# A change to a kernel

A Trainium2 kernel in raw Bass. Each change is traced through the code before it is run; then its result is given, and at the end why.

## The inputs

From the reference program:

~~~python
D_MODEL = 1024
BATCH = 1
SEQ = 1024
DEPTH = 2
N_MIXERS = 2
EXPAND = 2
D_INNER = EXPAND * D_MODEL
POOL_WINDOWS = (2, 4, 8, 16)
N_POOL_GROUPS = len(POOL_WINDOWS)
POOL_GROUP_DIM = D_INNER // N_POOL_GROUPS
SB_HEADS = 16
SB_QK_DIM = 64
SB_V_DIM = D_INNER // SB_HEADS
SB_QK_WIDTH = SB_HEADS * SB_QK_DIM
Q_BLOCK = 128
RMS_EPS = 1e-6
N_POOL_LAYERS = (DEPTH + 1) // 2
N_SB_LAYERS = DEPTH // 2
DEPTH_2 = 1
CHUNK = 64
N_MIXERS_2 = 3
N_LAYERS_A = len(range(0, DEPTH_2, N_MIXERS_2))
N_LAYERS_B = len(range(1, DEPTH_2, N_MIXERS_2))
N_LAYERS_C = len(range(2, DEPTH_2, N_MIXERS_2))
D_FF = 4 * D_MODEL
CONV_W = 4
GDN_DK = 128
GDN_DV = 128
GDN_HEADS = D_MODEL // GDN_DK
GDN_QK = GDN_HEADS * GDN_DK
GDN_V = GDN_HEADS * GDN_DV
GDN_CONV_CH = 2 * GDN_QK + GDN_V
GDN_IN = GDN_CONV_CH + GDN_V + 2 * GDN_HEADS
S5_GROUP = 16
S5_GROUPS = D_MODEL // S5_GROUP
S5_STATE = 64
M2_INNER = 2 * D_MODEL
M2_HEAD_DIM = 64
M2_HEADS = M2_INNER // M2_HEAD_DIM
M2_GROUPS = 8
def setup_inputs(seed=0):
    out = dict(first_inputs(seed))
    for name, value in second_inputs(seed + 1).items():
        if name != "x":
            out[name + "_2"] = value
    return out
def setup_inputs(seed=0):
    import zlib
    import numpy as np
    out = dict(_drawn_inputs(seed))
    spreads = {}
    factors = {'pool_scale': 4.441,
     'norm_mix_g_2': 3.075,
     'norm_mlp_g_2': 11.326,
     'gdn_o_norm_g_2': 17.82,
     'final_norm_g_2': 7.672}
    for name, (base, spread) in spreads.items():
        noise = np.random.default_rng([zlib.crc32(name.encode()), seed]).standard_normal(out[name].shape)
        drawn = base * np.exp(spread * noise) if base else spread * noise
        out[name] = __import__('jax').numpy.asarray(drawn.astype(out[name].dtype))
    for name, factor in factors.items():
        out[name] = (out[name] * factor).astype(out[name].dtype)
    return out
~~~

## The kernel

This version passes the check below. Parts that the changes do not touch are left out, as marked.

~~~python
import concourse.bass as bass
from concourse import mybir
from concourse.alu_op_type import AluOpType as ALU
from contextlib import ExitStack, contextmanager
import numpy as np
F32, F32R = mybir.dt.float32, mybir.dt.float32r
ACT = mybir.ActivationFunctionType
P = 128
S, D, DI = 1024, 1024, 2048
HALF = 512
KC, TT = D // P, S // P
GROUPS, WINDOWS = 4, (2, 4, 8, 16)
PAD = max(WINDOWS)
EPS = 1e-6
class Tally:
    def __init__(self, start=0):
        self.base, self.n, self.turn, self.per = start, 0, None, 0
    def add(self, k=1):
        self.n += k
        return self.value()
    def value(self, ahead=0):
        v = self.base + self.n + ahead
        assert v > 0 or self.turn is None
        return v if self.turn is None else self.turn * self.per + v
    @property
    def fixed(self):
        return self.base + self.n
@contextmanager
def turns(engine, count, per_turn):
    with engine.Fori(0, count) as i:
        for tally, per in per_turn:
            assert tally.turn is None and tally.n == 0 or tally.turn is None
            tally.base, tally.n, tally.turn, tally.per = tally.base + tally.n, 0, i, per
        yield i
        for tally, per in per_turn:
            assert tally.n == per, (tally.n, per)
    for tally, per in per_turn:
        tally.base, tally.n, tally.turn, tally.per = tally.base + per * count, 0, None, 0
SB_HEADS, SB_QK = 16, 64
HEADS, TAPS, LEVELS = 8, 4, 7
LN_EXP = 'natural_log_exp_and_others'
def build(nc, t, out, upto=99, dump=None):
    ctx = ExitStack()
    with ctx:
        at = [16640]
        def place(name, shape, dt=F32, offset=None):
            size = int(np.prod(shape[1:])) * 4
            if offset is None:
                offset = at[0]
                at[0] += (size + 31) // 32 * 32
            assert offset + size <= 229344, (name, offset + size)
            return nc.alloc_sbuf_tensor_at(name, shape, dt, offset=offset)
        def sem(name):
            return ctx.enter_context(nc.semaphore(name))
# ... lines 55 to 59 left out
        ident = place("identity", [P, P])
        mean_of = place("mean_matrix", [P, P])
        eps_col = place("eps_column", [P, 2])
# ... lines 63 to 80 left out
        squares = [nc.alloc_sbuf_tensor_at(f"squares_{s}", [P, S], F32, offset=free0 + KC * S * 4 + s * S * 4) for s in range(2)]
# ... lines 82 to 98 left out
        xc = place("conv_in", [P, TAPS - 1 + S])
        qT, kT, vT, gT = (place(n, [P, S]) for n in ("q_conv", "k_conv", "v_conv", "delta_gate"))
        qn, kn, qd, Gb = (place(n, [P, TT, P]) for n in ("q_normed", "k_normed", "q_decayed", "log_decay_row"))
        vn, kd, Dm, QD, NT, X, XT, oT = (place(n, [P, TT, P]) for n in
            ("v_by_token", "k_to_chunk_end", "decay_matrix", "qk_decayed", "system_T", "inverse", "inverse_T", "o_T"))
# ... lines 104 to 111 stand in the diff
        abT = nc.alloc_sbuf_tensor_at("ab_T", [64, S], F32, offset=X.manual_sbuf_range[0])
        gT8 = nc.alloc_sbuf_tensor_at("g_T", [8, S], F32, offset=XT.manual_sbuf_range[0])
        GT8 = nc.alloc_sbuf_tensor_at("log_decay_T", [8, TT, P], F32, offset=oT.manual_sbuf_range[0])
        reset = nc.alloc_sbuf_tensor_at("chunk_reset", [8, TT, P], F32, offset=NT.manual_sbuf_range[0])
# ... lines 116 to 124 stand in the diff
        stream_dram = nc.dram_tensor("stream_dram", (P, KC, S), F32).ap()
        y_dram = nc.dram_tensor("mixed_dram", (P, 2 * KC, S), F32).ap()
        psum = ctx.enter_context(nc.psum_tensor("banks", [P, 8, HALF], F32))
        weights_landed = [sem(f"weights_landed_{s}") for s in range(2)]
        weights_hi, weights_lo = sem("weights_hi_done"), sem("weights_lo_done")
        bank_full, bank_free = sem("bank_full"), sem("bank_free")
        consts_landed, consts_made, dve_step = sem("consts_landed"), sem("consts_made"), sem("dve_step")
        x_landed = [sem(f"x_landed_{j}") for j in range(4)]
        stream_done, state_hi, state_lo, square_done = sem("stream_done"), sem("state_hi"), sem("state_lo"), sem("square_done")
        norm_pe, norm_dve, norm_act = sem("norm_pe"), sem("norm_dve"), sem("norm_act")
        gate_in, gate_silu = sem("gate_in"), sem("gate_silu")
        pooled_in, pooled_hi_done, pooled_lo_done = sem("pooled_in"), sem("pooled_hi_done"), sem("pooled_lo_done")
        y_in, y_hi_done, y_lo_done = sem("y_in"), sem("y_hi_done"), sem("y_lo_done")
        out_stored, stream_saved = sem("out_stored"), sem("stream_saved")
        stream_back = [sem(f"stream_back_{s}") for s in range(2)]
        y_early_back = sem("y_early_back")
        logits_made, logits_taken, logits_clamped, log_done = sem("logits_made"), sem("logits_taken"), sem("logits_clamped"), sem("log_done")
        sp_made, sp_masked, sp_hi_done, sp_lo_done = sem("sp_made"), sem("sp_masked"), sem("sp_hi_done"), sem("sp_lo_done")
        suffix_made, arg_made, a_made, a_masked = sem("suffix_made"), sem("arg_made"), sem("a_made"), sem("a_masked")
        a_hi_done, a_lo_done, step_done, o_taken = sem("a_hi_done"), sem("a_lo_done"), sem("step_done"), sem("o_taken")
        staged_in, qk_hi_done, qk_lo_done, v_hi_done, v_lo_done = sem("staged_in"), sem("qk_hi_done"), sem("qk_lo_done"), sem("v_hi_done"), sem("v_lo_done")
        sb_gate_in, sb_gate_silu, sb_y_made, y_saved, act_step = sem("sb_gate_in"), sem("sb_gate_silu"), sem("sb_y_made"), sem("y_saved"), sem("act_step")
        ab_landed = sem("ab_landed")
        PRE = {n: i + 1 for i, n in enumerate(["ones", "zeros", "ab0", "ab1", "ax", "cl", "sp", "decay", "g", "G", "Gn", "bn", "gl", "dl", "neg"])}
        PRA = {n: i + 1 for i, n in enumerate(["exp", "ln", "alog", "beta", "kdec", "cd", "eg"])}
        hacc_c = nc.alloc_sbuf_tensor_at("stream_third", [P, KC, S], F32, offset=free0 + HEADS * S * 4)
        squares_c = [nc.alloc_sbuf_tensor_at(f"squares_c_{s}", [P, S], F32, offset=free0 + (HEADS + KC + s) * S * 4) for s in range(2)]
        mask_begun, delta_room = sem("mask_begun"), sem("delta_room")
# ... lines 153 to 172 stand in the diff
        class Events:
            def __init__(self, engine, mine):
                self.engine, self.mine, self.head, self.prep, self.next = engine, mine, 0, 0, [0, 0]
            def at(self, who, name):
                kind = 0 if (who, 0) in EVENTS and name in EVENTS[who, 0][1] else 1
                s, names = EVENTS[who, kind]
                return s, (self.head + self.prep * kind) * len(names) + names.index(name) + 1
            def wait(self, who, name):
                self.engine.wait_ge(*self.at(who, name))
            def did(self, name, ins):
                kind = 0 if (self.mine, 0) in EVENTS and name in EVENTS[self.mine, 0][1] else 1
                s, names = EVENTS[self.mine, kind]
                assert names[self.next[kind] % len(names)] == name, (name, names[self.next[kind] % len(names)])
                self.next[kind] += 1
                ins.then_inc(s, 1)
        HOPS = 44
# ... lines 189 to 194 left out
        def cols(step):
# ... lines 196 to 359 left out
        def _(pool):
# ... lines 361 to 365 left out
            pool.affine_select(out=ident[:, :], in_=ident[:, :], compare_op=ALU.not_equal, fill=1.0, base=0,
                               pattern=[[-1, P]], channel_multiplier=1).then_inc(consts_made, 1)
# ... lines 368 to 372 left out
            pool.affine_select(out=steps_on[:, :, :], in_=steps_on[:, :, :], compare_op=ALU.is_ge, fill=0.0, base=0,
                               pattern=[[1, GROUPS], [-1, 4]], channel_multiplier=0).then_inc(consts_made, 1)
# ... lines 375 to 381 left out
            pool.affine_select(out=scratch_keep[:, :], in_=scratch_keep[:, :], compare_op=ALU.is_ge, fill=0.0, base=0,
                               pattern=[[-1, P]], channel_multiplier=1).then_inc(consts_made, 1)
            pool.affine_select(out=scratch_rest[:, :], in_=scratch_rest[:, :], compare_op=ALU.is_gt, fill=0.0, base=0,
                               pattern=[[1, P]], channel_multiplier=-1).then_inc(consts_made, 1)
# ... lines 386 to 429 left out
                pair()
            pair()
            pair(last=True)
# ... lines 433 to 443 stand in the diff
                w = 1 << l
# ... lines 445 to 468 stand in the diff
            st_lo, sq, nd = Tally(), Tally(), Tally()
            ph, yh = Tally(), Tally()
            def gemm(kc, cols, rhs, ready=None):
# ... lines 472 to 474 left out
                for m in range(cols):
                    for h in range(2):
                        bank = half.fixed % 4
                        pe.wait_ge(bank_free, half.value(1))
# ... lines 479 to 505 left out
            for c in range(TT):
                if c % 2 == 0:
                    pe.wait_ge(x_landed[c // 2], 16)
                for kh in range(2):
                    bank = half.fixed % 4
# ... lines 511 to 528 left out
            def gemm_part(part_tile, h, k0, k1, rhs):
                slot, bank = part_tile % 2, half.fixed % 2
# ... lines 531 to 588 left out
            def pair(b, last=False):
                base = tile.fixed
# ... lines 591 to 614 left out
            for part in range(4):
                base = tile.fixed
# ... lines 617 to 642 left out
            gemm2 = lambda: [gemm_part(tile.fixed - h, h, 0, KC, A) for h in range(2)]
            def ring_tile():
                base = tile.fixed
# ... lines 646 to 652 stand in the diff
            pe.wait_ge(pre_act, PRA["beta"])
            for c in range(TT):
                pe.transpose(psum[:, 4, c * 8:c * 8 + 8], GT8[:, c, :], ident[0:8, 0:8])
                last = pe.transpose(psum[:, 6, c * 8:c * 8 + 8], abT[32:40, c * P:c * P + P], ident[32:40, 32:40])
            last.then_inc(pre_pe, 1)
            pe.wait_ge(pre_dve, PRE["Gn"])
            pe.matmul(psum[:, 5, 0:64], last_row[:, :], Gn[:, :, :].rearrange("p h c -> p (h c)"), start=True, stop=True).then_inc(pre_pe, 1)
            ev = Events(pe, "pe")
            def hop(n, last_head):
                base = tile_at[0]
                for f, k in triples(n):
                    if not last_head:
                        gemm_part(base + f // 2, f % 2, k, k + 1, A)
# ... lines 666 to 703 stand in the diff
                ev.prep = 0
                n = 0
                ev.wait("dve", "NT")
                for l in range(LEVELS):
                    ev.wait("dve", f"X_{l - 1}") if l else ev.wait("act", "xi")
# ... lines 709 to 721 left out
                    if l == 3:
                        pe.wait_ge(silu_done, v_silu[0])
                        ev.did("turn_v", turn_all(lambda c: vT[:, c * P:c * P + P], 2))
                    hop(n, last_head); n += 1
                ev.wait("dve", f"X_{LEVELS - 1}")
                ev.did(f"T{LEVELS - 1}", turn_all(lambda c: X[:, c, :], 6))
                ev.wait("act", f"XT{LEVELS - 1}")
                ev.wait("act", "vn")
                ev.wait("pool", "st0")
                ev.prep = 1
                for c in range(TT):
                    ob = psum[:, 2 + c // 4, (c % 4) * P:(c % 4) * P + P]
                    if c:
                        ev.wait("dve", f"St{c - 1}")
                    pe.matmul(psum[:, 4, 0:P], kn[:, c, :], St[:, :], start=True, stop=True)
                    ev.did(f"K{c}", pe.matmul(ob, St[:, :], qd[:, c, :], start=(c % 4 == 0), stop=False, skip_group_check=True)); hop(n, last_head); n += 1
                    ev.wait("dve", f"R{c}")
                    ev.did(f"U{c}", pe.matmul(psum[:, 5, 0:P], XT[:, c, :], R[:, :], start=True, stop=True)); hop(n, last_head); n += 1
# ... lines 740 to 765 stand in the diff
                v_silu[0] = 4 * e + 3
                head(False)
            ev.head = HEADS - 1
# ... lines 769 to 785 left out
            for c in range(TT):
                for kh in range(2):
                    bank = half.fixed % 4
# ... lines 789 to 794 left out
        def _(act):
            tile, landed, halves = Tally(), [Tally(), Tally()], Tally()
# ... lines 797 to 880 left out
            def split_v(b, e, hs):
                st_in.n += 0
                for h in hs:
                    act.wait_ge(bank_full, halves.value(1))
                    bank = halves.fixed % 2
# ... lines 886 to 938 left out
            with turns(act, 4, [(tile, 2), (landed[0], 16), (landed[1], 16), (halves, 4), (yb[0], 16), (yb[1], 16)]) as i:
                for m in range(2):
# ... lines 941 to 943 left out
                    act.activation(B_hi[:, bass.ds(2 * i + m, 1), :].rearrange("p a n -> p (a n)"), y_stage[m][:, :], ACT.Copy).then_inc(y_split_hi, 1)
# ... lines 945 to 952 left out
            act.wait_ge(pre_dve, PRE["cl"])
            act.activation(sp8[:, :], sp8[:, :], ACT.Exp).then_inc(pre_act, 1)
            act.wait_ge(pre_act, PRA["exp"])
            act.activation(sp8[:, :], sp8[:, :], ACT.Ln, bias=1.0).then_inc(pre_act, 1)
# ... lines 957 to 965 stand in the diff
                halves.add(2)
                if part < 2:
                    silu((qT, kT)[part])
            act.preload_act_table_set(LN_EXP)
            act.wait_ge(pre_dve, PRE["dl"])
            act.activation(kdec_s[:, :, :], kdec_s[:, :, :], ACT.Exp).then_inc(pre_act, 1)
            act.activation(cd_s[:, :, :], glast[:, :, :], ACT.Exp).then_inc(pre_act, 1)
            act.activation(eg_s[:, :, :], Gn[:, :, :], ACT.Exp).then_inc(pre_act, 1)
            ev = Events(act, "act")
            rl = Tally()
            def copy3(dst, src):
                return act.activation(dst, src, ACT.Copy)
# ... lines 978 to 997 stand in the diff
                act.activation(A_hi[:, k, :], y_g[:, k, :], ACT.Copy).then_inc(yg_hi, 1)
            def head(last_head):
                ev.next[0] = 0
                def fill(n):
                    if n in (36, 37) and last_head:
                        for k in range(4 * (n - 36), min(4 * (n - 35), HEADS - 1)):
                            round_mixed(k)
                    if n == 4:
                        silu(vT)
                        act.preload_act_table_set(LN_EXP)
# ... lines 1008 to 1030 stand in the diff
                    fill(n); n += 1
                    fill(n); n += 1
                    if l == 3:
                        ev.wait("pe", "turn_v")
                        ev.did("vn", copy3(flat(vn), bl(2)))
                    ev.wait("pe", f"T{l}")
                    ev.did(f"XT{l}", copy3(flat(XT), bl(6)))
                for c in range(TT):
# ... lines 1039 to 1054 stand in the diff
            head(True)
            ev.wait("dve", "y2")
            round_mixed(HEADS - 1)
            with turns(act, 4, [(tile, 2), (landed[0], 16), (landed[1], 16), (halves, 4)]):
# ... lines 1059 to 1076 left out
        def _(dve):
# ... lines 1078 to 1088 left out
            def take():
                bank = half.fixed % 4
# ... lines 1091 to 1109 left out
            for c in range(TT):
                for kh in range(2):
                    src = take()
                    ins = dve.tensor_copy(hacc[:, 4 * kh:4 * kh + 4, c * P:c * P + P], src.rearrange("p (k n) -> p k n", k=4))
# ... lines 1114 to 1119 left out
            with turns(dve, GROUPS, [(step, 4 * 6), (tile, 14), (half, 56), (gs, 4), (phd, 4), (yhd, 4)]) as g:
                for s in range(14):
                    split_weights()
                    if s < 4:
                        for h in range(2):
                            src = take()
                            ins = dve.tensor_tensor(xb[:, PAD + h * HALF:PAD + h * HALF + HALF], src, inv[:, h * HALF:h * HALF + HALF], ALU.mult)
# ... lines 1127 to 1316 left out
            for grp in range(2):
                with turns(dve, 4, [(tile, 2), (half, 4)] + [(ysh, 2), (back[0], 16), (back[1], 16)] * (grp == 0)) as i:
                    for m in range(2):
                        split_weights()
                        if grp == 0:
                            dve.wait_ge(y_split_hi, ysh.add())
                            one = lambda x: x[:, bass.ds(2 * i + m, 1), :].rearrange("p a n -> p (a n)")
                            dve.tensor_tensor(one(B_lo), y_stage[m][:, :], one(B_hi).bitcast(F32), ALU.subtract).then_inc(y_split_lo, 1)
                            dve.wait_ge(stream_back[m], back[m].add(16))
                        for h in range(2):
                            src = take()
                            dst = hacc_o[:, bass.ds(2 * i + m, 1), h * HALF:h * HALF + HALF].rearrange("p a n -> p (a n)")
# ... lines 1329 to 1347 left out
            def did(name, ins):
                pre[0] += 1
                assert PRE[name] == pre[0], name
                ins.then_inc(pre_dve, 1)
# ... lines 1352 to 1357 left out
            for h in range(2):
                src = take2()
                hs = slice(h * HALF, h * HALF + HALF)
                ins = dve.tensor_tensor(abT[:, hs], src[0:64, :], inv[0:64, hs], ALU.mult)
                ins.then_inc(bank_free, 1)
            dve.wait_ge(bank_free, half.value(4))
            dve.sem_inc(pre_dve, 2)
# ... lines 1365 to 1369 left out
            dve.wait_ge(pre_act, PRA["ln"])
# ... lines 1371 to 1375 left out
            after("g")
            did("G", dve.tensor_tensor_scan(GT8[:, :, :].rearrange("h c n -> h (c n)"), reset[:, :, :].rearrange("h c n -> h (c n)"), gT8[:, :], 0.0, ALU.mult, ALU.add))
            slo = Tally()
            cst = Tally()
            def evac(h):
                src = take2()
                dve.tensor_tensor(xc[:, TAPS - 1 + h * HALF:TAPS - 1 + (h + 1) * HALF], src, inv[:, h * HALF:(h + 1) * HALF], ALU.mult).then_inc(bank_free, 1)
            def tap(dst, i, which):
                w = conv_w[:, i, which]
                if i == 0:
                    dve.wait_ge(bank_free, half.value(4))
                    dve.tensor_scalar(dst[:, :], xc[:, 0:S], w, None, ALU.mult).then_inc(conv_step, 1)
                else:
                    dve.wait_ge(conv_step, cst.value())
                    ins = dve.scalar_tensor_tensor(out=dst[:, :], in0=xc[:, i:i + S], scalar=w, in1=dst[:, :], op0=ALU.mult, op1=ALU.add)
# ... lines 1391 to 1397 stand in the diff
                    if part < 2 or h == 0:
                        evac(h)
                if part < 2:
                    for i in range(TAPS):
                        tap((qT, kT)[part], i, slice(part * HEADS, part * HEADS + 1))
                    dve.wait_ge(silu_in, part + 1)
            dve.wait_ge(pre_pe, 1)
            pg = lambda b: psum[:, b, 0:64].rearrange("p (c h) -> p h c", h=8)
            did("Gn", dve.tensor_copy(Gn[:, :, :], pg(4)))
            did("bn", dve.tensor_copy(bn[:, :, :], pg(6)))
            dve.wait_ge(pre_pe, 2)
            did("gl", dve.tensor_copy(glast[:, :, :].rearrange("p h c -> p (h c)"), psum[:, 5, 0:64]))
            after("gl")
            did("dl", dve.tensor_tensor(kdec_s[:, :, :], glast[:, :, :], Gn[:, :, :], ALU.subtract))
            dve.wait_ge(pre_act, PRA["eg"])
# ... lines 1413 to 1450 stand in the diff
            def head(last_head, e):
                ev.next[0] = 0
                col = lambda x, c: x[:, one(e), c:c + 1].rearrange("p a b -> p (a b)")
                def fill(n):
                    if n == 0:
                        evac(1)
                    if n < TAPS:
                        tap(vT, n, one(e + 2 * HEADS))
                        if n == TAPS - 1:
                            dve.wait_ge(silu_in, si.add())
                    if n == 4 or n in (13, 24, 35) and not last_head:
                        split_weights()
                    if n in (28, 34):
                        h = (n - 28) // 6
                        src = take2()
                        dve.tensor_tensor(gT[:, h * HALF:(h + 1) * HALF], src, inv[:, h * HALF:(h + 1) * HALF], ALU.mult).then_inc(bank_free, 1)
                        if h == 1:
                            dve.wait_ge(bank_free, half.value(4))
                            dve.sem_inc(silu_in, 1)
                            si.add()
                    if last_head:
# ... lines 1472 to 1492 stand in the diff
                    w = 1 << l
                    ev.wait("pe", f"P{l}")
                    ev.did(f"P1_{l}", dve.tensor_tensor(P1[:, :, :], psum[:, 4, :].rearrange("p (c n) -> p c n", n=64),
# ... lines 1496 to 1502 left out
                for c in range(TT):
                    ev.wait("pe", f"K{c}")
                    ev.wait("act", "vn")
# ... lines 1506 to 1509 left out
                    fill(n); n += 1
                    ev.wait("pe", f"S{c}")
                    ev.did(f"St{c}", dve.scalar_tensor_tensor(out=St[:, :], in0=St[:, :], scalar=col(cd_s, c), in1=psum[:, 6, 0:P], op0=ALU.mult, op1=ALU.add))
# ... lines 1513 to 1546 stand in the diff
            head(True, HEADS - 1)
            for k in range(5, HEADS):
                rest_mixed(k)
            def add_to(hacc, m, h):
                src = take()
                dst = hacc[:, m, h * HALF:h * HALF + HALF] if not isinstance(m, tuple) else hacc[:, m[0], h * HALF:h * HALF + HALF].rearrange("p a n -> p (a n)")
                dve.tensor_tensor(dst, dst, src, ALU.add).then_inc(bank_free, 1)
# ... lines 1554 to 1559 left out
            dve.wait_ge(bank_free, half.value(4))
            dve.sem_inc(stream_done, 1)
            finish(4, hacc_c)
            for k in range(KC):
                ins = dve.tensor_copy(hacc_o[:, k, :], hacc_c[:, k, :])
# ... lines 1565 to 1619 left out
~~~

## The check

Each version is built for the chip and then run in the instruction-level simulator with its race detector on. The run must end, and the outputs must be finite and agree with the reference within bounds. A version can fail by a data race, a semaphore race, a deadlock, NaN or inf, wrong values, a read of memory that it has not written, or a refusal by the build. The simulator fills memory that was never written with NaN and refuses most reads of bytes that still belong to an earlier tile.

## Change 1, to the kernel above

~~~diff
--- before.py
+++ after.py
@@ -104,8 +104,6 @@
         Db = place("decay_times_beta", [P, TT, P])
         P1 = place("inverse_step", [P, TT, P // 2])
         St, R, vw = (place(n, [P, P]) for n in ("delta_state", "delta_residual", "delta_v_new"))
-        nrm = place("head_norms", [P, 3, 2 * TT])
-        nrm_o = place("output_norms", [P, 3, TT])
         lmask = place("level_masks", [P, LEVELS, P // 2])
         Gn, bn, glast, kdec_s, cd_s, eg_s = (place(n, [P, HEADS, TT]) for n in
             ("log_decay_by_token", "beta_by_token", "log_decay_chunk_end", "decay_to_end", "chunk_decay", "minus_decay_by_token"))
@@ -116,9 +114,9 @@
         sp8 = nc.alloc_sbuf_tensor_at("softplus_T", [8, S], F32, offset=QD.manual_sbuf_range[0])
         conv_w = place("conv_taps", [P, TAPS, 3 * HEADS])
         o_gain = place("o_norm_gain", [P, 1])
+        taps = place("conv_taps_of_head", [P, TAPS, 2])
         head_par = place("head_parameters", [8, 4])
         last_row = place("last_row_ones", [P, P])
-        one_col, dv_col = place("one_column", [P, 1]), place("mean_dv_column", [P, 1])
         g_dram = nc.dram_tensor("log_decay_dram", (HEADS, S), F32).ap()
         scratch_keep = nc.alloc_sbuf_tensor_at("suffix_matrix_f32", [P, P], F32, offset=free0)
         scratch_rest = nc.alloc_sbuf_tensor_at("rest_matrix_f32", [P, P], F32, offset=free0 + 512)
@@ -153,20 +151,21 @@
         y_back = [sem(f"y_back_{s}") for s in range(2)]
         y_split_hi, y_split_lo = sem("y_split_hi"), sem("y_split_lo")
         d_pe, d_dve, d_act, d_pool = sem("delta_products"), sem("delta_vector"), sem("delta_scalar"), sem("delta_masked")
+        taps_ready, conv_begun, conv_pool, conv_done = sem("taps_ready"), sem("conv_begun"), sem("conv_pool"), sem("conv_done")
         p_pe, p_dve, p_act, p_pool = sem("prep_products"), sem("prep_vector"), sem("prep_scalar"), sem("prep_masked")
         row_landed, conv_free, silu_in, silu_done, conv_step = sem("row_landed"), sem("conv_free"), sem("silu_in"), sem("silu_done"), sem("conv_step")
         pre_pe, pre_dve, pre_act, pre_pool, g_saved = sem("pre_products"), sem("pre_vector"), sem("pre_scalar"), sem("pre_pool"), sem("g_saved")
         c_consts, rescaled, relu_in, relu_hi, relu_lo, out_copied = sem("delta_consts_landed"), sem("rescaled"), sem("relu_in"), sem("relu_hi"), sem("relu_lo"), sem("out_copied")
         yg_hi, yg_lo = sem("delta_y_hi"), sem("delta_y_lo")
-        PE_PREP = ["sums", "spread", "turn_k", "scores"]
-        DVE_PREP = ["dsub", "dmin", "Db", "var", "qn", "kn", "qd", "kdec", "QD", "NT"]
-        ACT_PREP = ["expD", "expG", "sqq", "sqk", "ln", "rs", "xi"]
-        POOL_PREP = ["maskD", "st0"]
+        PE_PREP = ["q_sum0", "q_sum1", "k_sum0", "k_sum1", "turn_k", "scores_k", "scores"]
+        DVE_PREP = ["qn", "kn", "qd", "kdec", "NT", "QD"]
+        ACT_PREP = ["expD", "expG", "sqq", "q_ln0", "q_ln1", "q_root", "sqk", "k_ln0", "k_ln1", "k_root", "xi"]
+        POOL_PREP = ["dsub", "maskD", "Db", "st0"]
         PE_MAIN = (["P0", "P1", "T0", "Q1", "P2", "T1", "Q2", "P3", "T2", "Q3", "turn_v"]
                    + [f"{x}{l - (x == 'T')}" for l in range(4, LEVELS) for x in "PTQ"] + [f"T{LEVELS - 1}"]
-                   + [f"{x}{c}" for c in range(TT) for x in "KUS"] + ["osums", "ospread"])
+                   + [f"{x}{c}" for c in range(TT) for x in "KUS"] + ["osums"])
         DVE_MAIN = ([f"{x}{l}" for l in range(LEVELS) for x in ("P1_", "X_")]
-                    + [f"{x}{c}" for c in range(TT) for x in ("R", "vw", "St")] + ["oT", "ovar", "y1", "y2"])
+                    + [f"{x}{c}" for c in range(TT) for x in ("R", "vw", "St")] + ["oT", "y1", "y2"])
         ACT_MAIN = ["XT0", "XT1", "XT2", "vn", "XT3", "XT4", "XT5", "XT6", "osq", "oln", "ors"]
         EVENTS = {("pe", 0): (d_pe, PE_MAIN), ("dve", 0): (d_dve, DVE_MAIN), ("act", 0): (d_act, ACT_MAIN),
                   ("pe", 1): (p_pe, PE_PREP), ("dve", 1): (p_dve, DVE_PREP), ("act", 1): (p_act, ACT_PREP), ("pool", 1): (p_pool, POOL_PREP)}
@@ -433,11 +432,9 @@
             pool.wait_ge(stream_saved, 32)
             pool.wait_ge(delta_room, 1)
             pool.memset(last_row[:, :], 1.0).then_inc(pre_pool, 1)
-            pool.memset(one_col[:, :], 1.0).then_inc(pre_pool, 1)
-            pool.memset(dv_col[:, :], 1.0 / P).then_inc(pre_pool, 1)
             pool.memset(xc[:, 0:TAPS - 1], 0.0).then_inc(pre_pool, 1)
             pool.memset(lmask[:, :, :], 1.0).then_inc(pre_pool, 1)
-            pool.wait_ge(pre_pool, 5)
+            pool.wait_ge(pre_pool, 3)
             pool.affine_select(out=last_row[:, :], in_=last_row[:, :], compare_op=ALU.is_ge, fill=0.0, base=-(P - 1),
                                pattern=[[0, P]], channel_multiplier=1).then_inc(pre_pool, 1)
             for l in range(LEVELS):
@@ -445,24 +442,52 @@
                 v = lmask[:, l, :].rearrange("p (b w) -> p b w", w=w)
                 pool.affine_select(out=v, in_=v, compare_op=ALU.is_ge, fill=0.0, base=-w, pattern=[[-2 * w, P // (2 * w)], [0, w]],
                                    channel_multiplier=1).then_inc(pre_pool, 1)
-                pool.wait_ge(pre_pool, 7 + 2 * l)
+                pool.wait_ge(pre_pool, 5 + 2 * l)
                 pool.affine_select(out=v, in_=v, compare_op=ALU.is_ge, fill=0.0, base=2 * w - 1, pattern=[[2 * w, P // (2 * w)], [0, w]],
                                    channel_multiplier=-1).then_inc(pre_pool, 1)
             ev = Events(pool, "pool")
-            def prepare():
+            rw = Tally()
+            per_chunk = lambda x, f: x[:, slice(f, f + 1) if isinstance(f, int) else bass.ds(f, 1), :].rearrange("p a c -> p c a").to_broadcast([P, TT, P])
+            def decay_matrix(f):
+                pool.wait_ge(row_landed, rw.add(16))
+                pool.sem_inc(mask_begun, 1)
+                ev.did("dsub", pool.tensor_tensor(Dm[:, :, :], Gb[:, :, :], per_chunk(Gn, f), ALU.subtract))
+                ev.wait("pool", "dsub")
+                pool.sem_inc(mask_begun, 1)
+                ev.did("maskD", pool.affine_select(out=Dm[:, :, :], in_=Dm[:, :, :], compare_op=ALU.is_ge, fill=-1e5, base=0,
+                                                   pattern=[[0, TT], [1, P]], channel_multiplier=-1))
                 ev.wait("act", "expD")
                 pool.sem_inc(mask_begun, 1)
-                ev.did("maskD", pool.affine_select(out=Dm[:, :, :], in_=Dm[:, :, :], compare_op=ALU.is_ge, fill=0.0, base=0,
-                                                   pattern=[[0, TT], [1, P]], channel_multiplier=-1))
+                ev.did("Db", pool.tensor_tensor(Db[:, :, :], Dm[:, :, :], per_chunk(bn, f), ALU.mult))
+            def clear_state():
                 ev.wait("dve", "kn")
                 pool.sem_inc(mask_begun, 1)
                 ev.did("st0", pool.memset(St[:, :], 0.0))
-            pool.wait_ge(pre_pool, 6 + 2 * LEVELS)
-            prepare()
+            pool.wait_ge(pre_pool, 4 + 2 * LEVELS)
+            pool.wait_ge(pre_dve, PRE["bn"])
+            decay_matrix(0)
+            clear_state()
             ev.prep = 1
-            with turns(pool, HEADS - 1, []) as e:
+            begun, stepped = Tally(), Tally()
+            def convolve(dst, kind):
+                pool.wait_ge(conv_begun, begun.add())
+                for i in range(1, TAPS):
+                    if i > 1:
+                        pool.wait_ge(conv_pool, stepped.value())
+                    pool.sem_inc(mask_begun, 1)
+                    pool.scalar_tensor_tensor(out=dst[:, :], in0=xc[:, i:i + S], scalar=taps[:, i, kind:kind + 1], in1=dst[:, :],
+                                              op0=ALU.mult, op1=ALU.add).then_inc(conv_pool if i < TAPS - 1 else conv_done, 1)
+                    if i < TAPS - 1:
+                        stepped.add()
+            with turns(pool, HEADS - 1, [(begun, 2), (stepped, 4), (rw, 16)]) as e:
                 ev.head = e
-                prepare()
+                convolve(qT, 0)
+                ev.prep = 0
+                ev.wait("dve", "NT")
+                ev.prep = 1
+                decay_matrix(e + 1)
+                convolve(kT, 1)
+                clear_state()
         @block.tensor
         def _(pe):
             tile, half = Tally(), Tally()
@@ -646,7 +671,7 @@
                 for h in range(2):
                     gemm_part(base, h, 0, KC, A)
             ring_tile()
-            pe.wait_ge(pre_pool, 6 + 2 * LEVELS)
+            pe.wait_ge(pre_pool, 4 + 2 * LEVELS)
             for part in range(3):
                 ring_tile()
             pe.wait_ge(pre_dve, PRE["G"])
@@ -666,38 +691,31 @@
                     elif f // 2 == 2:
                         gemm_part(base, f % 2, k, k + 1, A)
             tile_at = [0]
-            def sums(n, srcs, col):
-                for i, src in enumerate(srcs):
-                    for c in range(TT):
-                        last = pe.matmul(psum[:, n, i * TT + c:i * TT + c + 1], src[:, c, :], col, start=(i == 0 and c == 0), stop=True, skip_group_check=True)
-                return last
-            def spread(banks, cols, src):
-                for i, bank in enumerate(banks):
-                    for c in range(TT):
-                        last = pe.matmul(psum[:, bank + c // 4, (c % 4) * P:(c % 4) * P + P], src[:, 2, cols[i] + c:cols[i] + c + 1].to_broadcast([P, P]),
-                                         ident[:, :], start=True, stop=True)
-                return last
             def turn_all(src, bank):
                 for c in range(TT):
                     last = pe.transpose(psum[:, bank + c // 4, (c % 4) * P:(c % 4) * P + P], src(c), ident[:, :])
                 return last
             def even(c, l):
                 return X[:, c, :].rearrange("p (b two w) -> p b two w", two=2, w=1 << l)[:, :, 0, :]
-            def norm_sums():
-                ev.wait("act", "sqk")
-                ev.did("sums", sums(7, (X, NT), one_col[:, :]))
-            def prepare_scores(n=None, osums=lambda: None, ospread=lambda: None):
-                fill = (lambda: None) if n is None else (lambda: (hop(n[0], False), n.append(n.pop() + 1)))
-                ev.wait("act", "rs")
-                ev.did("spread", spread((4, 6), (0, TT), nrm)); fill()
-                osums(); fill()
+            def norm_sum(which, h):
+                squares = (X, NT)["qk".index(which)]
+                if which == "k" and h == 0:
+                    ev.wait("act", "q_ln1")
+                ev.wait("act", f"{which}_ln0") if h else ev.wait("act", f"sq{which}")
+                ev.did(f"{which}_sum{h}", pe.matmul(psum[:, 7, :], mean_of[:, :], squares[:, 4 * h:4 * h + 4, :].rearrange("p c n -> p (c n)"), start=True, stop=True))
+            def prepare_scores(fill=lambda: None, osums=None):
+                if osums:
+                    osums()
+                fill()
                 ev.wait("dve", "kn")
                 ev.did("turn_k", turn_all(lambda c: kn[:, c, :], 2)); fill()
                 for c in range(TT):
-                    pe.matmul(psum[:, 4 + c // 4, (c % 4) * P:(c % 4) * P + P], kn[:, c, :], kn[:, c, :], start=True, stop=True)
+                    last = pe.matmul(psum[:, 4 + c // 4, (c % 4) * P:(c % 4) * P + P], kn[:, c, :], kn[:, c, :], start=True, stop=True)
+                ev.did("scores_k", last); fill()
+                ev.wait("act", "oln") if osums else ev.wait("act", "k_root")
+                for c in range(TT):
                     last = pe.matmul(psum[:, 6 + c // 4, (c % 4) * P:(c % 4) * P + P], kn[:, c, :], qn[:, c, :], start=True, stop=True)
                 ev.did("scores", last); fill()
-                ospread(); fill()
             def head(last_head):
                 ev.next[0] = 0
                 tile_at[0] = tile.fixed
@@ -740,26 +758,29 @@
                     ev.wait("dve", f"vw{c}")
                     pe.matmul(psum[:, 6, 0:P], kd[:, c, :], vw[:, :], start=True, stop=True)
                     ev.did(f"S{c}", pe.matmul(ob, vw[:, :], QD[:, c, :], start=False, stop=True, skip_group_check=True)); hop(n, last_head); n += 1
-                    if c == 5 and not last_head:
-                        norm_sums()
+                    if c in (2, 3, 5, 6) and not last_head:
+                        norm_sum("qk"[c > 4], (c - 2) % 3)
                 ev.wait("dve", f"St{TT - 1}")
                 def osums():
                     ev.wait("act", "osq")
-                    ev.did("osums", sums(2, (kd,), dv_col[:, :]))
-                    ev.wait("dve", "ovar")
-                def ospread():
-                    ev.wait("act", "ors")
-                    if not last_head:
-                        ev.wait("dve", "kdec")
-                    ev.did("ospread", spread((6 if last_head else 2,), (0,), nrm_o))
+                    for h in range(2):
+                        last = pe.matmul(psum[:, 6 + h, :], mean_of[:, :], vn[:, 4 * h:4 * h + 4, :].rearrange("p c n -> p (c n)"), start=True, stop=True)
+                    ev.did("osums", last)
                 if last_head:
                     osums()
-                    ospread()
                 else:
-                    prepare_scores([n], osums, ospread)
-                    hop(HOPS - 1, False)
+                    at_hop = [n]
+                    def fill():
+                        hop(at_hop[0], False)
+                        at_hop[0] += 1
+                    prepare_scores(fill, osums)
+                    fill()
+                    fill()
+                    assert at_hop[0] == HOPS
             v_silu, ygl = [0], Tally()
-            norm_sums()
+            for which in "qk":
+                for h in range(2):
+                    norm_sum(which, h)
             prepare_scores()
             with turns(pe, HEADS - 1, [(tile, 4), (half, 8)]) as e:
                 ev.head = e
@@ -957,9 +978,13 @@
             act.wait_ge(c_consts, 16 * 7)
             act.activation(head_par[:, 2:3], head_par[:, 0:1], ACT.Exp).then_inc(pre_act, 1)
             act.activation(abT[32:40, :], abT[32:40, :], ACT.Sigmoid).then_inc(pre_act, 1)
-            sl_in = Tally()
-            def silu(buf):
-                act.wait_ge(silu_in, sl_in.add())
+            sl_in, cd_in, sdn = Tally(), Tally(), Tally()
+            def silu(buf, convolved=False):
+                sdn.add()
+                if convolved:
+                    act.wait_ge(conv_done, cd_in.add())
+                else:
+                    act.wait_ge(silu_in, sl_in.add())
                 act.activation(buf[:, :], buf[:, :], ACT.Silu).then_inc(silu_done, 1)
             for part in range(3):
                 split_weights(halves.value())
@@ -978,20 +1003,25 @@
             flat = lambda x: x[:, :, :].rearrange("p c n -> p (c n)")
             bl = lambda b: psum[:, b:b + 2, :].rearrange("p b n -> p (b n)")
             def decays():
-                ev.wait("dve", "dmin")
+                ev.wait("pool", "maskD")
                 ev.did("expD", act.activation(Dm[:, :, :], Dm[:, :, :], ACT.Exp))
                 ev.did("expG", act.activation(Gb[:, :, :], Gb[:, :, :], ACT.Exp))
             def squares_q():
-                act.wait_ge(silu_done, sl_in.value())
+                act.wait_ge(silu_done, sdn.value())
                 ev.did("sqq", act.activation(flat(X), qT[:, :], ACT.Square))
             def squares_k():
-                act.wait_ge(silu_done, sl_in.value())
+                act.wait_ge(silu_done, sdn.value())
                 ev.did("sqk", act.activation(flat(NT), kT[:, :], ACT.Square))
-            def norm_roots():
-                ev.wait("dve", "var")
-                ev.did("ln", act.activation(nrm[:, 1, :], nrm[:, 0, :], ACT.Ln))
-                ev.wait("act", "ln")
-                ev.did("rs", act.activation(nrm[:, 2, :], nrm[:, 1, :], ACT.Exp, scale=-0.5))
+            def norm_roots(which):
+                squares = (X, NT)["qk".index(which)]
+                for h in range(2):
+                    ev.wait("pe", f"{which}_sum{h}")
+                    ev.did(f"{which}_ln{h}", act.activation(squares[:, 4 * h:4 * h + 4, :].rearrange("p c n -> p (c n)"), psum[:, 7, :], ACT.Ln,
+                                                            bias=eps_col[:, 0:1], scale=float(D)))
+                ev.wait("act", f"{which}_ln1")
+                ev.did(f"{which}_root", act.activation(flat(squares), flat(squares), ACT.Exp, scale=-0.5))
+            def begin_inverse():
+                ev.wait("dve", "qn")
                 idb = ident[:, :].rearrange("p (a n) -> p a n", a=1).to_broadcast([P, TT, P])
                 ev.did("xi", copy3(X[:, :, :], idb))
             def round_mixed(k):
@@ -1008,23 +1038,25 @@
                     if n == 35:
                         silu(gT)
                         act.preload_act_table_set(LN_EXP)
-                    if n == 2 or n in (13, 24, 35) and not last_head:
+                    if n == 2 or n in (13, 24, 34) and not last_head:
                         split_weights(halves.value())
                         halves.add(2)
                     if last_head:
                         return
                     if n == 17:
-                        silu(qT)
+                        silu(qT, True)
                         act.preload_act_table_set(LN_EXP)
                         decays()
                     if n == 20:
                         squares_q()
                     if n == 28:
-                        silu(kT)
+                        silu(kT, True)
                         act.preload_act_table_set(LN_EXP)
                         squares_k()
+                    if n == 26:
+                        norm_roots("q")
                     if n == 34:
-                        norm_roots()
+                        norm_roots("k")
                 ev.prep = 1
                 n = 0
                 for l in range(LEVELS):
@@ -1039,16 +1071,20 @@
                     for x in range(3):
                         fill(n); n += 1
                 ev.wait("dve", "oT")
-                ev.did("osq", act.activation(kd[:, :, :], oT[:, :, :], ACT.Square))
-                ev.wait("dve", "ovar")
-                ev.did("oln", act.activation(nrm_o[:, 1, :], nrm_o[:, 0, :], ACT.Ln))
+                ev.did("osq", act.activation(vn[:, :, :], oT[:, :, :], ACT.Square))
+                if not last_head:
+                    begin_inverse()
+                ev.wait("pe", "osums")
+                ev.did("oln", act.activation(flat(vn), bl(6), ACT.Ln, bias=eps_col[:, 0:1], scale=float(D // P)))
                 ev.wait("act", "oln")
-                ev.did("ors", act.activation(nrm_o[:, 2, :], nrm_o[:, 1, :], ACT.Exp, scale=-0.5))
+                ev.did("ors", act.activation(flat(vn), flat(vn), ACT.Exp, scale=-0.5))
             decays()
             squares_q()
+            norm_roots("q")
             squares_k()
-            norm_roots()
-            with turns(act, HEADS - 1, [(tile, 4), (landed[0], 32), (landed[1], 32), (halves, 8), (sl_in, 4)]) as e:
+            norm_roots("k")
+            begin_inverse()
+            with turns(act, HEADS - 1, [(tile, 4), (landed[0], 32), (landed[1], 32), (halves, 8), (sl_in, 2), (cd_in, 2), (sdn, 4)]) as e:
                 ev.head = e
                 head(False)
             ev.head = HEADS - 1
@@ -1391,7 +1427,7 @@
                     ins.then_inc(conv_step if i < TAPS - 1 else silu_in, 1)
                 if i < TAPS - 1:
                     cst.add()
-            dve.wait_ge(pre_pool, 6 + 2 * LEVELS)
+            dve.wait_ge(pre_pool, 4 + 2 * LEVELS)
             for part in range(3):
                 split_weights()
                 for h in range(2):
@@ -1413,38 +1449,29 @@
             did("neg", dve.tensor_scalar(eg_s[:, :, :], eg_s[:, :, :], -1.0, None, ALU.mult))
             after("neg")
             ev = Events(dve, "dve")
-            rw = Tally()
-            si = Tally(2)
+            si, sdn, cdn, tpr = Tally(2), Tally(2), Tally(), Tally()
             gsil = Tally()
             flat = lambda x: x[:, :, :].rearrange("p c n -> p (c n)")
             bl = lambda b: psum[:, b:b + 2, :].rearrange("p b n -> p (b n)")
             b3 = lambda b: psum[:, b:b + 2, :].rearrange("p b (c n) -> p (b c) n", n=P)
             one = lambda i: slice(i, i + 1) if isinstance(i, int) else bass.ds(i, 1)
             per_chunk = lambda x, f: x[:, one(f), :].rearrange("p a c -> p c a").to_broadcast([P, TT, P])
-            def decay_arg(f):
-                dve.wait_ge(row_landed, rw.add(16))
-                ev.did("dsub", dve.tensor_tensor(Dm[:, :, :], Gb[:, :, :], per_chunk(Gn, f), ALU.subtract))
-                ev.wait("dve", "dsub")
-                ev.did("dmin", dve.tensor_scalar(Dm[:, :, :], Dm[:, :, :], 0.0, None, ALU.min))
-            def decay_beta(f):
-                ev.wait("pool", "maskD")
-                ev.did("Db", dve.tensor_tensor(Db[:, :, :], Dm[:, :, :], per_chunk(bn, f), ALU.mult))
-            def variance():
-                ev.wait("pe", "sums")
-                ev.did("var", dve.tensor_scalar(nrm[:, 0, :], psum[:, 7, 0:2 * TT], EPS, None, ALU.add))
-            def prepare_qk(f, fill=lambda: None, between=lambda: None):
-                ev.wait("pe", "spread")
-                ev.did("qn", dve.scalar_tensor_tensor(out=flat(qn), in0=bl(4), scalar=float(P) ** -0.5, in1=qT[:, :], op0=ALU.mult, op1=ALU.mult)); fill()
-                between()
-                ev.did("kn", dve.tensor_tensor(flat(kn), bl(6), kT[:, :], ALU.mult)); fill()
+            def prepare_qk(f, fill=lambda: None, y1=lambda: None):
+                ev.wait("act", "q_root")
+                ev.did("qn", dve.scalar_tensor_tensor(out=flat(qn), in0=flat(X), scalar=float(P) ** -0.5, in1=qT[:, :], op0=ALU.mult, op1=ALU.mult)); fill()
+                ev.wait("act", "k_root")
+                ev.did("kn", dve.tensor_tensor(flat(kn), flat(NT), kT[:, :], ALU.mult)); fill()
                 ev.wait("act", "expG")
                 ev.wait("dve", "qn")
                 ev.did("qd", dve.tensor_tensor(flat(qd), flat(qn), flat(Gb), ALU.mult)); fill()
                 ev.wait("pe", "turn_k")
                 ev.did("kdec", dve.tensor_tensor(kd[:, :, :], b3(2), per_chunk(kdec_s, f), ALU.mult)); fill()
+                ev.wait("pe", "scores_k")
+                ev.wait("pool", "Db")
+                ev.did("NT", dve.tensor_tensor(flat(NT), bl(4), flat(Db), ALU.mult)); fill()
+                y1()
                 ev.wait("pe", "scores")
                 ev.did("QD", dve.tensor_tensor(flat(QD), bl(6), flat(Dm), ALU.mult))
-                ev.did("NT", dve.tensor_tensor(flat(NT), bl(4), flat(Db), ALU.mult)); fill()
             def rest_mixed(k):
                 dve.wait_ge(yg_hi, k + 1)
                 dve.tensor_tensor(A_lo[:, k, :], y_g[:, k, :], A_hi[:, k, :].bitcast(F32), ALU.subtract).then_inc(yg_lo, 1)
@@ -1472,21 +1499,21 @@
                         return
                     if n in (6, 12):
                         evac((n - 6) // 6)
-                    if n in (17, 23):
-                        evac((n - 17) // 6)
+                    if n in (18, 23):
+                        evac((n - 18) // 5)
                     if n == 39:
                         evac(0)
-                    if n == 14:
-                        decay_arg(e + 1)
-                    if n == 21:
-                        decay_beta(e + 1)
-                    if n == 33:
-                        variance()
-                    for start, dst, which in ((13, qT, 0), (24, kT, 1)):
-                        if start <= n < start + 4:
-                            tap(dst, n - start, one(e + which * HEADS + 1))
-                            if n == start + 3:
-                                dve.wait_ge(silu_in, si.add())
+                    if n == 5:
+                        dve.tensor_copy(taps[:, :, :], conv_w[:, :, 0:2 * HEADS].rearrange("p t (k h) -> p t k h", h=HEADS)[:, :, :, one(e + 1)]
+                                        .rearrange("p t k a -> p t (k a)")).then_inc(taps_ready, 1)
+                    for start, dst, which in ((12, qT, 0), (23, kT, 1)):
+                        if n == start:
+                            dve.wait_ge(bank_free, half.value(4))
+                            if which == 0:
+                                dve.wait_ge(taps_ready, tpr.add())
+                            dve.tensor_scalar(dst[:, :], xc[:, 0:S], taps[:, 0, which:which + 1], None, ALU.mult).then_inc(conv_begun, 1)
+                    if n in (17, 38):
+                        dve.wait_ge(conv_done, cdn.add())
                 n = 0
                 ev.prep = 1
                 for l in range(LEVELS):
@@ -1513,34 +1540,27 @@
                     fill(n); n += 1
                 ev.did("oT", dve.tensor_copy(flat(oT), bl(2)))
                 fill(n); n += 1
-                def output_variance():
-                    ev.wait("pe", "osums")
-                    ev.did("ovar", dve.tensor_scalar(nrm_o[:, 0, :], psum[:, 2, 0:TT], EPS, None, ALU.add))
+                def normed_output():
+                    ev.wait("act", "ors")
+                    ev.did("y1", dve.tensor_tensor(flat(oT), flat(oT), flat(vn), ALU.mult))
                 if last_head:
-                    for k in range(2):
+                    for k in range(5):
                         rest_mixed(k)
-                    output_variance()
-                    for k in range(2, 5):
-                        rest_mixed(k)
+                    normed_output()
                 else:
                     hops = [n]
                     def next_fill():
                         fill(hops[0])
                         hops[0] += 1
-                    prepare_qk(e + 1, next_fill, output_variance)
-                ev.wait("pe", "ospread")
-                ev.did("y1", dve.tensor_tensor(flat(oT), flat(oT), bl(6 if last_head else 2), ALU.mult))
-                dve.wait_ge(silu_done, si.value())
+                    prepare_qk(e + 1, next_fill, normed_output)
+                dve.wait_ge(silu_done, sdn.add(2 if last_head else 4))
                 ev.wait("dve", "y1")
                 yb = y_g[:, one(e), :].rearrange("p a n -> p (a n)")
                 ev.did("y2", dve.scalar_tensor_tensor(out=yb, in0=flat(oT), scalar=o_gain[:, :], in1=gT[:, :], op0=ALU.mult, op1=ALU.mult))
                 if last_head:
                     ev.wait("dve", "y2")
-            decay_arg(0)
-            decay_beta(0)
-            variance()
             prepare_qk(0)
-            with turns(dve, HEADS - 1, [(tile, 4), (half, 8), (rw, 16), (si, 4), (cst, 9)]) as e:
+            with turns(dve, HEADS - 1, [(tile, 4), (half, 8), (si, 2), (cst, 3), (sdn, 4), (cdn, 2), (tpr, 1)]) as e:
                 ev.head = e
                 head(False, e)
             ev.head = HEADS - 1
~~~

### Trace

1. The hunks, in order.
- Buffers: `nrm`, `nrm_o`, `one_col`, `dv_col` go; `taps` [P,4,2] comes. SBUF shrinks.
- Four semaphores are added. The PE, DVE, ACT and POOL event lists change; `NT` now precedes `QD`.
- Pool: two memsets go, so the counts become 3, 5+2l and 18. Pool takes over `dsub`, `Db`, and taps 1..3 of the q and k convolutions; its mask now has fill -1e5.
- PE: norm sums become `mean_of` products into bank 7; output sums go to banks 6 and 7; the scores split into `scores_k` (banks 4, 5) and `scores` (banks 6, 7).
- ACT: `Ln`/`Exp` in place in `X`, `NT`, `vn`; `silu(buf, True)` waits on `conv_done`; a split moves from 35 to 34.
- DVE: tap 0 only for q and k, an evacuation moves from 17 to 18, `y1` sits between `NT` and `QD`, tallies change.

2. Pool setup. Three memsets give 3, `last_row` select gives 4. Level l=0: first select makes 5, wait 5, second makes 6. At l=6: wait 17, then 18 = 4+14. The printed PE, DVE and Pool waits all say 18. The initial `decay_matrix(0)` waits `PRE["bn"]`, which is after `Gn`, so both operands are written.

3. Event order. ACT: expD, expG at fill 17, sqq 20, q_ln0/q_ln1/q_root 26, sqk 28, k roots 34, xi at the end; this is the list. PE: `(c-2)%3` for c=2,3,5,6 gives q0, q1, k0, k1, then turn_k, scores_k, scores. DVE: qn, kn, qd, kdec, NT, QD. Pool: dsub, maskD, Db, st0. All four agree with `did`'s assertion.

4. Hops. The old PE tail made five fills and then hop 43, so n is 38 after the chunk loop and 14 before it. New fills: 38 after osums, 39 turn_k, 40 scores_k, 41 scores, then 42 and 43; `at_hop[0] == 44` holds. DVE: 38 after oT, then 39 to 43 in `prepare_qk`, the same as before.

5. Tallies. `begun` adds 2 per head; `stepped` adds 2 per convolution, 4 per head; `rw` starts at base 16 and waits 32 in head 0. `cst` has 3 for v only. `si` has v and g, 2. `sdn` on DVE: 2+4e+4 at `y2`, matching the four silus; the last head adds 2. ACT `sdn` at fill 20 of head 0 is 2 (initial) + v + q = 4, correct. PE's `4 * e + 3` still names the v silu.

6. Is `xc` overwritten under Pool? q: evacuations at 6 and 12, tap 0 at 12 after `bank_free`, `conv_begun`; DVE waits `conv_done` at 17, evacuates k at 18 and 23, starts kT at 23, waits again at 38, and evacuates v at 39. Every Pool read falls between a begin and a done. `taps` is written at 5, waited through `taps_ready` at 12, and rewritten only after the wait at 38 of the previous head.

7. Does the later evacuation starve PE? 64 product steps over 44 hops, if `triples` divides them evenly (it is left out): half 2 ends near hop 16, and its bank is needed again near hop 22. Evacuation at 18 fits.

8. Deadlock between PE and ACT? PE at c=2 waits `sqq`; ACT at 17 needs `conv_done` (DVE fill 12) and `maskD` (row and `NT` of this head); neither needs c=2. PE at c=3 waits `q_ln0`, reached after ACT's split at 24, tied to products near hop 21; PE has passed hop 25. PE at c=6, after hop 34, waits `k_ln0`; ACT's split at 34 is tied to the gate tile, ended near hop 32. `silu(gT)` at 35 needs DVE fill 34, after `S6`, which PE has issued before waiting. The tail runs osq, xi (needs qn), osums, oln, ors; `scores` waits oln, `y1` waits ors, `QD` waits scores. No cycle.

9. Bank 7. `T6` used 6 and 7, and `XT6` has read them before ACT reaches fill 20. q_sum1 waits q_ln0, k_sum0 waits q_ln1, k_sum1 waits k_ln0. osums overwrites bank 7 after `osq`, which ACT issues after k_ln1. Bank 6 is protected by the wait on `St7`; `scores` by `oln`. For turn_k, banks 2 and 3 were read by `oT`, which `osq` follows.

10. Is `QD` now unprotected? PE starts the next head on `NT`, and `QD` comes later on DVE. PE reads QD at S0, after `vw0`; T0 writes banks 6, 7 after `P1` in the list, whose level begins with `X_0`. Pool overwrites `Dm`, which `QD` reads, having waited only `NT` but also `conv_begun`, incremented at DVE fill 12. Each signal sits on a DVE instruction queued behind `QD`. The Trainium skill, "PSUM — Partial Sum Buffer", calls the VectorE queue strict FIFO and says engine-attached updates fire on completion. It does not state completion order in so many words. The suspicion closes with a little doubt left.

11. Scratch reuse. `X` squares at 20 follow XT6; xi waits `qn`, the last reader. `NT` holds the k roots until `kn`, then DVE overwrites it itself. `vn` is squared after `oT`, hence after R7; the next `vn` copy needs the v silu, fed by DVE taps behind `y1`. `Db` is rewritten after `NT`.

12. Values. For a matrix of 1/D, scale D gives the sum plus EPS for q and k, and D//P = 8 gives the mean over 128 for the output. The fills of `mean_of` and `eps_col` are left out; the names agree. The mask keeps n-p >= 0, where the row difference should be non-positive; -1e5 exponentiates to 0, so no inf. The output of `mean_of` is the sum in every partition, the layout of qT and oT.

13. Operands. Pool touches only SBUF in every new instruction, as the Trainium skill's PSUM page requires. Pool's chained taps work on the same partitions and also wait `conv_pool`. `mask_begun` gets more increments; any waiter on it is left out. The merge `p t k a -> p t (k a)` has a of size 1; the passing code merges size-1 axes.

14. Weighing: no certain fault. The riskiest new access is Pool's write of `Dm` against `QD`'s read, closed by `conv_begun` on DVE's queue. Unseen waiters on `mask_begun` and the legality of the merge are the remaining doubts. The forecast is a pass.

Verdict before the run: it passes the check (chance of passing: 79 in 100).

### Result

The version was refused by the build.

~~~text
ValueError: I-1913: Engine Pool is invalid for TensorScalarPtr instruction. Must be DVE. A scalar_tensor_tensor runs only on the Vector engine (DVE), and the compiler refuses the program. Use nc.vector.scalar_tensor_tensor
  line 1637, in kernel: build(nc, t, out)
  line 358, in build: @block.gpsimd
  line 484, in _: convolve(qT, 0)
  line 478, in convolve: pool.scalar_tensor_tensor(out=dst[:, :], in0=xc[:, i:i + S], scalar=taps[:, i, kind:kind + 1], in1=dst[:, :],
~~~

## Trying a fix

The message names instruction `TensorScalarPtr` on engine Pool, at line 478 inside `convolve`, reached from `convolve(qT, 0)` at line 484. The change's `pool.scalar_tensor_tensor` multiplies a window of `xc` by a per-partition column of `taps` and adds `dst`; the build accepts that only on DVE. Step 13 checked memory, not the instruction's engine. The `kT` call runs the same line. This repair keeps taps 1 to 3 on Pool with permitted instructions: `tensor_tensor` products with a broadcast column, then sums. The product needs S words of scratch. `Db` has that size and is dead from `QD` of one head until its next write, provided that write follows the k convolution. This avoids a new 4 KiB buffer in a space total that is not fully printed.

~~~diff
--- before.py
+++ after.py
@@ -457,4 +457,5 @@
                 ev.did("maskD", pool.affine_select(out=Dm[:, :, :], in_=Dm[:, :, :], compare_op=ALU.is_ge, fill=-1e5, base=0,
                                                    pattern=[[0, TT], [1, P]], channel_multiplier=-1))
+            def decay_beta(f):
                 ev.wait("act", "expD")
                 pool.sem_inc(mask_begun, 1)
@@ -467,7 +468,9 @@
             pool.wait_ge(pre_dve, PRE["bn"])
             decay_matrix(0)
+            decay_beta(0)
             clear_state()
             ev.prep = 1
-            begun, stepped = Tally(), Tally()
+            begun, stepped, convolved = Tally(), Tally(), Tally()
+            product = Db[:, :, :].rearrange("p c n -> p (c n)")
             def convolve(dst, kind):
                 pool.wait_ge(conv_begun, begun.add())
@@ -476,16 +479,19 @@
                         pool.wait_ge(conv_pool, stepped.value())
                     pool.sem_inc(mask_begun, 1)
-                    pool.scalar_tensor_tensor(out=dst[:, :], in0=xc[:, i:i + S], scalar=taps[:, i, kind:kind + 1], in1=dst[:, :],
-                                              op0=ALU.mult, op1=ALU.add).then_inc(conv_pool if i < TAPS - 1 else conv_done, 1)
+                    pool.tensor_tensor(product, xc[:, i:i + S], taps[:, i, kind:kind + 1].to_broadcast([P, S]), ALU.mult).then_inc(conv_pool, 1)
+                    pool.wait_ge(conv_pool, stepped.add())
+                    pool.tensor_tensor(dst[:, :], dst[:, :], product, ALU.add).then_inc(conv_pool if i < TAPS - 1 else conv_done, 1)
                     if i < TAPS - 1:
                         stepped.add()
-            with turns(pool, HEADS - 1, [(begun, 2), (stepped, 4), (rw, 16)]) as e:
+            with turns(pool, HEADS - 1, [(begun, 2), (stepped, 10), (convolved, 2), (rw, 16)]) as e:
                 ev.head = e
+                ev.prep = 0
+                ev.wait("dve", "QD")
+                ev.prep = 1
                 convolve(qT, 0)
-                ev.prep = 0
-                ev.wait("dve", "NT")
-                ev.prep = 1
                 decay_matrix(e + 1)
                 convolve(kT, 1)
+                pool.wait_ge(conv_done, convolved.add(2))
+                decay_beta(e + 1)
                 clear_state()
         @block.tensor
~~~

Pool now issues only `tensor_tensor` in `convolve`. Each convolution adds 5 to `conv_pool`, 10 per head, and 1 to `conv_done`, 2 per head. Waiting for `QD` frees `Db` and `Dm`; the later wait on `conv_done` protects `product` from the new `Db`. That write still precedes `kn`, so no cycle appears. The refusal came before the DVE block was built, so the untried merge in the `taps` copy, or an unseen user of `Db`, may show next. Chance of passing: 60 in 100.

The patched version passed the check.

The run confirms that Pool `tensor_tensor` calls replace the refused instruction; the patched version was not run on a chip. It cures the fault and keeps taps 1 to 3 of the q and k convolutions on Pool. It gives up the fused multiply-add, the q convolution now waits for `QD`, and the `Db` product now waits for the k convolution. That no left-out line uses `Db` while it holds `product` cannot be read from the printed code; only the pass speaks for it. "That write still precedes `kn`" is false as an order of events: it precedes Pool's wait for `kn`, and `NT` waits for `Db`. Waiting for `QD` was not tested alone.

## Why change 1 failed

The deciding rule comes from the message: the Vector engine alone runs `scalar_tensor_tensor`, wherever its operands lie. Before the change all convolution taps of q and k went through `tap`, whose multiply-add is `dve.scalar_tensor_tensor`, so the instruction and its engine matched. The build refuses at the first call, before any wait or value matters.

On a chip. The build refuses this version, so no program exists and nothing reaches a chip.

The trace in hindsight. Step 13 fell short. Its sentence "Pool touches only SBUF in every new instruction" is true, but the step assumed that Pool has the opcode. Step 14 then drew the false conclusions: "no certain fault", that the waiters on `mask_begun` and the merge were all of "the remaining doubts", and the forecast of a pass. Step 1 had recorded that Pool takes over taps 1..3, so the place was visited. In the printed kernel before the change, every `scalar_tensor_tensor` is issued by `dve`, while `pool` issues `memset` and `affine_select`. The move was a first use on this engine, and nothing in the trace supported it. The printed code hints at the rule but does not state it.

Step 10 closed the overwrite of `Dm` through `conv_begun`. That chain holds as in-order reasoning on the DVE queue, but it was not run alone: the patched version waits for `QD` itself, so its pass does not test the weaker order.

Step 13's doubt about the `p t k a -> p t (k a)` merge is settled for the check, since the patched version keeps that line and passes. Step 14's other doubt, unseen waiters on `mask_begun`, caused no failure there either. The counts in steps 2 to 5 recheck for the version they trace; the patch raises `stepped` to 10 per head.

To carry over. When a change moves an instruction to another engine, check that this engine accepts that very instruction, apart from whether it can reach the operands' memory.
